# A change to a kernel

A Trainium2 kernel in raw Bass. Each change is traced through the code before it is run; then its result is given, and at the end why.

## The inputs

From the reference program:

~~~python
D_MODEL = 1024
BATCH = 1
SEQ = 512
DEPTH = 1
D_RWKV = D_MODEL
RWKV_HEAD = 64
RWKV_HEADS = D_RWKV // RWKV_HEAD
LORA_W = 64
LORA_A = 64
LORA_G = 128
DECAY_SCALE = math.exp(-0.5)
GN_EPS = 64e-5
D_CONV = D_MODEL
CONV_WIDTH = 31
N_EXPERTS = 64
TOP_K = 8
N_GROUPS = 8
TOPK_GROUPS = 4
D_EXPERT = 256
D_SHARED = 256
ROUTED_SCALE = 2.5
MOE_BLOCK = 1024
N_BRANCH = 2
LN_EPS = 1e-5
RW_SPLITS = (D_RWKV, D_RWKV, D_RWKV, LORA_W, LORA_W, LORA_A, LORA_A, LORA_G)
RW_COLS = sum(RW_SPLITS)
P_TOTAL = RW_COLS + 2 * D_CONV + N_BRANCH * D_MODEL
kernel_name = "hybrid_rwkv7_conformer_moe_encoder"
_drawn_inputs = setup_inputs
def setup_inputs(seed: int = 0) -> dict:
    key = jax.random.key(seed)
    ks = iter(jax.random.split(key, 48))
    L, D, E, F, Fs = DEPTH, D_MODEL, N_EXPERTS, D_EXPERT, D_SHARED
    beta = (8.0 * DEPTH) ** -0.25
    nrm = lambda shape, s: jax.random.normal(next(ks), shape, jnp.float32) * s
    uni = lambda shape, lo, hi: jax.random.uniform(next(ks), shape, jnp.float32, lo, hi)
    gain = lambda shape: 1.0 + nrm(shape, 0.05)
    return {
        "x": nrm((BATCH, SEQ, D), 1.0),
        "c": nrm((BATCH, D), 1.0),
        "ada_w": nrm((L, D, 6 * D), 0.5 * D ** -0.5),
        "ada_b": nrm((L, 6 * D), 0.02),
        "w_in": nrm((L, D, P_TOTAL), D ** -0.5),
        "shift_mu": uni((L, 2, RW_COLS), 0.0, 0.5),
        "w0": uni((L, 2, D_RWKV), -5.0, 1.0),
        "w_up": nrm((L, 2, LORA_W, D_RWKV), 0.1),
        "a0": nrm((L, 2, D_RWKV), 0.2),
        "a_up": nrm((L, 2, LORA_A, D_RWKV), 0.5 * LORA_A ** -0.5),
        "g_up": nrm((L, LORA_G, D_RWKV), LORA_G ** -0.5),
        "k_k": 0.85 + nrm((L, D_RWKV), 0.05),
        "k_a": gain((L, D_RWKV)),
        "r_k": nrm((L, RWKV_HEADS, RWKV_HEAD), 0.1),
        "lnx_w": gain((L, D_RWKV)),
        "lnx_b": nrm((L, D_RWKV), 0.02),
        "conv_w": nrm((L, CONV_WIDTH, D_CONV), CONV_WIDTH ** -0.5),
        "conv_b": nrm((L, D_CONV), 0.02),
        "cnorm_w": gain((L, D_CONV)),
        "cnorm_b": nrm((L, D_CONV), 0.02),
        "cpw_w": nrm((L, D_CONV, D), beta * D_CONV ** -0.5),
        "cpw_b": nrm((L, D), 0.02),
        "gate_b": nrm((L, N_BRANCH, D), 0.1),
        "w_o": nrm((L, D, D), beta * D ** -0.5),
        "ln1_w": gain((L, D)),
        "ln1_b": nrm((L, D), 0.02),
        "router_w": nrm((L, D, E), D ** -0.5),
        "router_b": nrm((L, E), 0.01),
        "exp_gate": nrm((L, E, D, F), D ** -0.5),
        "exp_up": nrm((L, E, D, F), D ** -0.5),
        "exp_down": nrm((L, E, F, D), beta * F ** -0.5),
        "sh_gate": nrm((L, D, Fs), D ** -0.5),
        "sh_up": nrm((L, D, Fs), D ** -0.5),
        "sh_down": nrm((L, Fs, D), beta * Fs ** -0.5),
        "ln2_w": gain((L, D)),
        "ln2_b": nrm((L, D), 0.02),
    }
def setup_inputs(seed=0):
    import zlib
    import numpy as np
    out = dict(_drawn_inputs(seed))
    spreads = {}
    factors = {'lnx_b': 2.804, 'conv_b': 2.867, 'cnorm_b': 3.016, 'ln2_b': 2.943, 'cnorm_w': 2.823}
    for name, (base, spread) in spreads.items():
        noise = np.random.default_rng([zlib.crc32(name.encode()), seed]).standard_normal(out[name].shape)
        drawn = base * np.exp(spread * noise) if base else spread * noise
        out[name] = __import__('jax').numpy.asarray(drawn.astype(out[name].dtype))
    for name, factor in factors.items():
        out[name] = (out[name] * factor).astype(out[name].dtype)
    return out
~~~

## The kernel

This version passes the check below. Parts that the changes do not touch are left out, as marked.

~~~python
from contextlib import ExitStack
import math
import concourse.bass as bass
from concourse import mybir
F32 = mybir.dt.float32
I32 = mybir.dt.int32
F32R = mybir.dt.float32r
ALU = mybir.AluOpType
ACT = mybir.ActivationFunctionType
AX_X = mybir.AxisListType.X
P = 128
T = 512
D = 1024
KC = D // P
TT = T // P
CW = 31
PAD = CW // 2
LN_EPS = 1e-5
RW_COLS = 3 * D + 4 * 64 + 128
# ... lines 20 to 22 left out
def hold(pool, sem, value, held):
    pool.wait_ge(sem, value)
    pool.sem_inc(held, 1)
class Chain:
    def __init__(self, eng, sem, held=None):
        self.eng, self.sem, self.n, self.trip, self.held = eng, sem, 0, 0, held
# ... lines 29 to 33 left out
    def mark(self, ins):
        ins.then_inc(self.sem, 1)
        self.n += 1
    def wait(self, but=0):
        if self.held is None:
            self.eng.wait_ge(self.sem, self.trip + self.n - but)
        else:
            hold(self.eng, self.sem, self.trip + self.n, self.held)
# ... lines 42 to 44 left out
class Scope:
# ... lines 46 to 51 left out
    def sb(self, name, shape, dt=F32):
        return self.ctx.enter_context(self.nc.sbuf_tensor(f"{self.stage}_{name}", list(shape), dt))
    def ps(self, name, shape=(P, 512)):
        return self.ctx.enter_context(self.nc.psum_tensor(f"{self.stage}_{name}", list(shape), F32))
    def sem(self, name):
        self.sems.append(self.nc.alloc_semaphore(f"{self.stage}_{name}"))
        return self.sems[-1]
# ... lines 59 to 63 left out
def scan_masks(nc, g, ch, mlow, mup, mg):
    sum64, mean64, cmask = (g[n] for n in ("sum64", "mean64", "cmask"))
    def keep(ap, base, pattern, mult, op=ALU.is_ge):
# ... lines 67 to 95 left out
    for name, wide in (("mlow", mlow), ("mup", mup)):
        narrow = g[name]
        ch(nc.gpsimd.tensor_tensor(narrow[:], wide[:, 0:below, 0:half], wide[:, 0:below, half:C], ALU.add))
        for at in (C, C + half):
            ch(nc.gpsimd.tensor_tensor(narrow[:], narrow[:], wide[:, 0:below, at:at + half], ALU.add))
# ... lines 101 to 105 left out
def columns(vec, n=KC):
    return vec.rearrange("(k p) -> p k", p=P)
N_COLS, N_PAR = 6, 7
def modulation_and_norm(nc, g, x, c, ada_w, ada_b, shift_mu, conv_w, conv_b, cnorm_w, cnorm_b, cpw_b, gate_b,
                        w0, a0, k_k, k_a, r_k, lnx_w, lnx_b, w_in):
    with ExitStack() as ctx:
        s = Scope(nc, ctx, "mod")
        GROUP = 512
        NG = 2 * D // GROUP
# ... lines 115 to 117 left out
        prow, rrow, cwr = s.sb("prow", [P, P]), s.sb("rrow", [P, P]), g["inb0"][0:CW].rearrange("p a t -> p (a t)")[:, 0:D]
        xs = g["wo0"][:].rearrange("p k n -> p (k n)").rearrange("p (t d) -> p t d", t=TT)
        xn = xs
        ccol = s.sb("ccol", [P, KC])
        bcol = s.sb("bcol", [P, 2, KC])
        mod = s.sb("mod", [P, 2, KC])
# ... lines 124 to 134 left out
        part_done = s.sem("part_done")
        tp = [s.ps(f"tp{i}") for i in range(4)]
        x_in, c_in, w_high = s.sem("x_in"), s.sem("c_in"), s.sem("w_high")
        w_pre = [s.sem(f"w_pre{n}") for n in range(RAW)]
        mod_cols, tp_high, col_done = s.sem("mod_cols"), s.sem("tp_high"), s.sem("col_done")
        aw_in = [s.sem(f"aw_in{i}") for i in range(NG)]
        silu_done, mod_done, var_done, std_done, xn_done, tp_done, tp_used, dve, masks = (s.sem(n) for n in (
            "silu_done mod_done var_done std_done xn_done tp_done tp_used dve masks".split()))
        rows_in, rows_turned, rows_read = s.sem("rows_in"), s.sem("rows_turned"), s.sem("rows_read")
# ... lines 144 to 147 left out
        def _(sp):
            sp.dma_start(ccol[:], columns(c[0])).then_inc(c_in, 16)
            sp.dma_start(xs[:], x[0].rearrange("(n p) d -> p n d", p=P)).then_inc(x_in, 16)
# ... lines 151 to 159 left out
        def _(act):
            def load_rows(to, at, vec):
                n = vec.shape[0]
                act.dma_start(to[at:at + n], vec).then_inc(rows_in, 16)
# ... lines 164 to 168 left out
            for n, vec in enumerate((conv_b, cnorm_w, cnorm_b, cpw_b)):
# ... lines 170 to 172 left out
            load_rows(prow, BIAS_ROW, split(ada_b[0, 0:2 * D]))
# ... lines 174 to 183 left out
            nc.scalar.activation(std[:], mv[:, :, 1], ACT.Sqrt, bias=g["eps"][:, 0:1]).then_inc(std_done, 1)
# ... lines 185 to 197 left out
        def _(pe):
            def turn(k):
                for t in range(TT):
                    ins = nc.tensor.transpose(tp[k % 4][:, t * P:(t + 1) * P], xn[:, t, k * P:(k + 1) * P], g["ident"][:])
                ins.then_inc(tp_done, 1)
# ... lines 203 to 230 left out
            for k in range(4):
                turn(k)
# ... lines 233 to 236 left out
            for k in range(4, KC):
                pe.wait_ge(tp_used, k - 3)
                turn(k)
        @block.vector
        def _(v):
# ... lines 242 to 263 left out
            for t in range(TT):
                for h in range(2):
                    ch.mark(nc.vector.bn_stats(stats[:, t, h, :], xs[:, t, h * 512:(h + 1) * 512]))
# ... lines 267 to 271 left out
            for t in range(TT):
                nc.vector.tensor_scalar(xn[:, t, :], xs[:, t, :], mv[:, t, 0:1], rstd[:, t:t + 1],
# ... lines 274 to 280 left out
            def u_of(h):
                cs = slice(4 * h, 4 * h + 4)
                v.wait_ge(col_done, 2 * (h + 1))
                nc.vector.scalar_tensor_tensor(mod[:, 1, cs], mc[h][:, 4:8], 1.0, bcol[:, 1, cs], ALU.add, ALU.add).then_inc(mod_cols, 1)
                nc.vector.tensor_tensor(mod[:, 0, cs], mc[h][:, 0:4], bcol[:, 0, cs], ALU.add).then_inc(mod_cols, 1)
                v.wait_ge(mod_cols, 2 * (h + 1))
                for k in range(4 * h, 4 * h + 4):
                    v.wait_ge(tp_done, k + 1)
                    nc.vector.tensor_scalar(u1[:, k], tp[k % 4][:], mod[:, 1, k:k + 1], mod[:, 0, k:k + 1],
# ... lines 290 to 312 left out
RAW, SPLIT, BANKS_P, N_ST = 5, 4, 5, 4
MOD_AFTER = list(range(20, 44, 3))
def weight_tile(w_in, cpw_w, n):
# ... lines 316 to 318 left out
    at = TILE0[kind] + i
    return w_in[0].rearrange("(k p) n -> p k n", p=P)[:, :, at * P:(at + 1) * P]
# ... lines 321 to 334 left out
def projections_and_conv(nc, g, ada_w, ada_b, w_in, cpw_w, w_up, a_up):
    with ExitStack() as ctx:
# ... lines 337 to 350 left out
        MG = 4 * D // KC
# ... lines 352 to 362 left out
        bank = [s.ps(f"bank{i}") for i in range(BANKS_P)]
        pstat, pmod, prow = s.ps("pstat"), s.ps("pmod"), s.ps("prow")
        w_at = [s.sem(f"w_at{i}") for i in range(RAW)]
        aw_at = [s.sem(f"aw_at{i}") for i in range(2)]
        stored = [s.sem(f"stored{i}") for i in range(N_ST)]
        taken = [s.sem(f"taken{i}") for i in range(BANKS_P)]
# ... lines 369 to 371 left out
        S = {n: s.sem(n) for n in names}
        keeps = [n for n, (kind, _) in enumerate(TILES) if kind not in ("ha", "hb", "gb")]
        slot_of = {n: (q % N_ST, q // N_ST) for q, n in enumerate(keeps)}
# ... lines 375 to 383 left out
        def _(sp):
# ... lines 385 to 388 left out
            def load_mod(c):
                if c >= 2:
                    sp.wait_ge(S["mod_done"], c - 1)
                sp.dma_start(aw[:, c % 2], ada_w[0, :, 2 * D + c * MG:2 * D + (c + 1) * MG].rearrange("(k p) n -> p k n", p=P)) \
# ... lines 393 to 399 left out
            def load_scan():
# ... lines 401 to 411 left out
                for d in range(2):
                    for w, up in enumerate((w_up, a_up)):
                        sp.dma_start(wst0[HEADS[d if w == 0 else 1 - d], w], up[0, d, :, 0:P]).then_inc(S["wst_in"], 16)
            sp.dma_start(brow[:], ada_b[0, 2 * D:].rearrange("(r p) -> r p", p=MG)).then_inc(S["brow_in"], 16)
            for n in range(RAW, N + RAW + 3):
# ... lines 417 to 429 left out
                if m == N_U:
                    sp.wait_ge(S["mrow_done"], 1)
                    sp.dma_start(g["mod"][0, 2 * D:].rearrange("(r p) -> r p", p=MG), mrow[:]).then_inc(S["mod_out"], 16)
# ... lines 433 to 467 left out
        def _(pe):
            def product(n):
# ... lines 470 to 474 left out
                for k in range(KC):
# ... lines 476 to 479 left out
                    for m, (a, x) in enumerate(((w_hi, u_hi), (w_lo, u_hi), (w_hi, u_lo))):
                        ins = nc.tensor.matmul(bank[b][:], a[:, slot, k], x[:, k], start=(k == 0 and m == 0),
# ... lines 482 to 511 left out
            def low_rank(d):
# ... lines 513 to 519 left out
                for h in range(2):
                    ts = slice(h * T // 2, (h + 1) * T // 2)
                    for w, o in enumerate((pmod, prow)):
# ... lines 523 to 544 left out
        def _(act):
# ... lines 546 to 550 left out
            def evict(n):
                kind, i = TILES[n]
                src, out = bank[n % BANKS_P][:], taken[n % BANKS_P]
                act.wait_ge(S["tile_done"], n + 1)
                if kind == "hb":
                    if i >= 2:
                        wait_taken(act, n - 3)
                    nc.scalar.activation(sg[:, i % 2], src, ACT.Sigmoid).then_inc(out, 1)
                elif kind == "ga":
                    nc.scalar.activation(wait_stored(act, n), src, ACT.Sigmoid, bias=cols[:, 4, i:i + 1]).then_inc(out, 1)
                elif kind == "gb":
                    nc.scalar.activation(gb[:, i], src, ACT.Sigmoid, bias=cols[:, 5, i:i + 1]).then_inc(out, 1)
                elif kind in RKV or kind == "lora":
                    tile = TILE0[kind] + i
                    nc.scalar.activation(wait_stored(act, n), src, ACT.Copy, scale=mu[:, 2, tile:tile + 1]).then_inc(S["base_done"], 1)
# ... lines 566 to 574 left out
            def root():
                act.wait_ge(S["var_done"], 1)
                nc.scalar.activation(rs[:], pstat[:], ACT.Sqrt, bias=g["eps"][:, 0:1]).then_inc(S["std_done"], 1)
            def silu(ks):
                for k in ks:
                    act.wait_ge(S["nrm"], k + 1)
                    nc.scalar.activation(hc[:, k], hc[:, k], ACT.Silu, scale=cols[:, 1, k:k + 1], bias=cols[:, 2, k:k + 1]) \
# ... lines 582 to 588 left out
            def squares_kk():
                act.wait_ge(S["inb_in"], 48)
                act.wait_ge(S["mod_done"], KC)
                nc.scalar.activation(kk0, inb0[:, 1], ACT.Copy, scale=par[:, 0, 4:5]).then_inc(S["kk_done"], 1)
                nc.scalar.activation(sq2, inb0[:, 1], ACT.Square, scale=par[:, 0, 4:5]).then_inc(S["kk_sq"], 1)
# ... lines 594 to 597 left out
            def tanh_parts(d):
                act.wait_ge(S["zw"], 2 * d + 2)
                nc.scalar.activation(tw[d], pmod[:], ACT.Tanh, scale=0.5, bias=par[:, 0, d:d + 1]).then_inc(S["th"], 1)
                nc.scalar.activation(ta[d], prow[:], ACT.Tanh, scale=0.5, bias=par[:, 0, 2 + d:3 + d]).then_inc(S["th"], 1)
            def exps(d):
# ... lines 603 to 608 left out
                nc.scalar.activation(Ls[d], Ls[d], ACT.Exp, scale=-1.0).then_inc(S["exps"], 1)
            for n in range(N):
# ... lines 611 to 620 left out
                if n == 4 * KC:
                    act.wait_ge(S["lora_in"], 64)
                    nc.scalar.activation(lo[:, 2], lo[:, 2], ACT.Sigmoid).then_inc(S["lo_tanh"], 1)
                if n == E_CONV + 2:
                    squares_kk()
                if n == E_CONV + 4:
                    root()
# ... lines 628 to 643 left out
        def _(v):
            ch = Chain(v, S["taps"])
            progress = [0]
            def low(n):
                if n >= SPLIT:
                    v.wait_ge(S["w_high"], n - SPLIT + 1)
                nc.vector.tensor_tensor(w_lo[:, n % SPLIT], w[:, n % RAW], w_hi[:, n % SPLIT].bitcast(F32), ALU.subtract) \
                  .then_inc(S["w_low"], 1)
            def evict(n):
                kind, i = TILES[n]
                src, out = bank[n % BANKS_P], taken[n % BANKS_P]
# ... lines 655 to 669 left out
            def taps(count):
                for _ in range(count):
                    q, at = divmod(progress[0], 2 * CW)
                    j, k = at // 2, 2 * q + at % 2
                    progress[0] += 1
                    if at == 0:
# ... lines 676 to 680 left out
                    else:
                        ch.wait(0 if at == 2 * CW - 1 else 1)
# ... lines 683 to 709 left out
            for n in range(2, SPLIT):
                low(n)
            for n in range(N + 1):
# ... lines 713 to 716 left out
                if SPLIT <= n + 3 < N:
                    low(n + 3)
# ... lines 719 to 742 left out
def constants(nc, g):
    with ExitStack() as ctx:
        s = Scope(nc, ctx, "const")
        ms, done = s.sem("ms"), s.sem("done")
        block = ctx.enter_context(nc.Block())
        @block.gpsimd
        def _(pool):
# ... lines 750 to 754 left out
            nc.gpsimd.memset(g["mean1024"][:], 1.0 / D).then_inc(done, 1)
# ... lines 756 to 761 left out
PAIRS = D // P
# ... lines 763 to 804 left out
def rwkv(nc, g, w_up, a_up, g_up, w_o):
    plan = BankPlan()
    with ExitStack() as ctx:
# ... lines 808 to 821 left out
        GC = g["GC"]
# ... lines 823 to 841 left out
        full = [s.sem(f"full{i}") for i in range(N_BANKS)]
        free = [s.sem(f"free{i}") for i in range(N_BANKS)]
        names = """gst_ready kk_sq kk_done th logw rated scanned edone exps kk_rn normed kb_ready qr_ready masks e0_done start_ready
            ra_ready sx_ready t_full tn_ready tt_ready s_full s_ready ys_done y_full y_read rkk bon_done gm_done cent squared scaled
            merged wo_in vchain pchain""".split()
        S = {n: s.sem(n) for n in names}
        in_ready, wst_ready = ([s.sem(f"{n}{i}") for i in range(2)] for n in ("in_ready", "wst_ready"))
        fin_ready = [s.sem(f"fin_ready{i}") for i in range(3)]
# ... lines 850 to 861 left out
        def after(eng, sem, count):
            if count > 0:
                eng.wait_ge(sem, count)
# ... lines 865 to 878 left out
        def _(sp):
            sp.sem_inc(in_ready[0], 48)
            sp.sem_inc(wst_ready[0], 64)
            def load_inputs(p):
# ... lines 883 to 889 left out
                for d in range(2):
                    for w, up in enumerate((w_up, a_up)):
# ... lines 892 to 925 left out
        def _(pool):
# ... lines 927 to 1011 left out
            def level_masks():
                for d, (low, high) in enumerate(((mlow, mup), (mup, mlow))):
                    last = mj[d][:, STEPS]
                    ch.mark(nc.gpsimd.memset(last, 0.0))
                    for b in range(2):
                        at = side[:, b:b + 1]
                        ch.mark(nc.gpsimd.tensor_scalar(mj[d][:, 0, b], high[:, 0], at, -1.0, ALU.mult, ALU.mult))
                        for twice in range(2):
                            ch.mark(nc.gpsimd.tensor_scalar(mz[d][:, twice, b], high[:, 0], at, -1.0, ALU.mult, ALU.mult))
                        ch.mark(nc.gpsimd.tensor_scalar(mj[d][:, 1:STEPS, b], low[:, 1:STEPS], at, -1.0, ALU.mult, ALU.mult))
# ... lines 1022 to 1053 left out
        def _(pe):
# ... lines 1055 to 1115 left out
            def turn(name, J):
                if not job(J):
                    return
                p, d = divmod(J, 2)
                if name == "TV":
                    pe.wait_ge(in_ready[p % 2], 48 * (p // 2 + 1))
                else:
                    pe.wait_ge(S["qr_ready" if name == "TQ" else "kb_ready"], J + 1)
                o = begin(name, J)
                for i in range(QUAD):
                    ns = slice(2 * i, 2 * i + 2)
                    src = {"TV": inb[p % 2][:, 2, i * P:(i + 1) * P], "TQ": flat(QRI[d][:, 0, ns]), "TK": flat(KB[d][:, 0, ns]),
                           "TB": flat(KB[d][:, 1, ns])}[name]
                    ins = nc.tensor.transpose(o[:, i * P:(i + 1) * P], src, g["ident"][:])
                end(ins, name, J)
# ... lines 1131 to 1140 left out
            def load_start(J):
# ... lines 1142 to 1146 left out
                for c in range(2):
                    for q, src in enumerate((T0s[J % 2], Tts[J % 2])):
# ... lines 1149 to 1195 left out
            def value_sums(J, at):
# ... lines 1197 to 1199 left out
                if at == 0:
# ... lines 1201 to 1208 left out
                of_y, of_s = at, 1 - at
                for i in range(QUAD):
                    for h in range(2):
                        n, c = QUAD * h + i, 2 * i + of_y
                        cs, ks = slice(c * C, (c + 1) * C), HEADS[of_y]
                        ins = add(ybank[HEADS[h], cs], Vtm[ks, n], MKs[d][ks, n, 1], d == 0 and at == 0 and i == 0)
                    for h in range(2):
# ... lines 1216 to 1219 left out
                        ins = add(sbank[HEADS[h], cs], Kt[ks, n], Vtm[ks, n],
                                  at == 0 and i == (0 if order(d)[NCH - 1] != of_s else 1))
                ins.then_inc(S["ys_done"], 1)
            def applied_sums(J, at):
# ... lines 1224 to 1229 left out
                pe.wait_ge(S["ys_done"], 4 * J + 2 + at)
                of_y, of_s = at, 1 - at
# ... lines 1232 to 1242 left out
                ins.then_inc(S["ys_done" if at == 0 else "s_full"], 1)
# ... lines 1244 to 1268 left out
            for p in range(-2, PAIRS + 1):
# ... lines 1270 to 1277 left out
                turn("TQ", J)
                value_sums(J - 1, 1)
                off_product(J, 2)
                turn("TV", J)
# ... lines 1282 to 1302 left out
                turn("TB", J)
                turn("TK", J)
# ... lines 1305 to 1318 left out
                turn("TQ", J + 1)
# ... lines 1320 to 1334 left out
                turn("TB", J + 1)
                step_inverse(J + 1, 5)
                state(J, 6)
                turn("TK", J + 1)
# ... lines 1339 to 1345 left out
        def _(act):
            def squares(p):
# ... lines 1348 to 1351 left out
                nc.scalar.activation(kk[p % 2][:], inb[p % 2][:, 1], ACT.Copy, scale=par[:, p, 4:5]).then_inc(S["kk_done"], 1)
                if ("SS", 2 * p - 2) in plan.place:
                    wait_full(act, "SS", 2 * p - 2)
                nc.scalar.activation(sq2[:], inb[p % 2][:, 1], ACT.Square, scale=par[:, p, 4:5]).then_inc(S["kk_sq"], 1)
            def tanh_parts(q):
# ... lines 1357 to 1362 left out
                nc.scalar.activation(tw[:], o[:, 0], ACT.Tanh, scale=0.5, bias=par[:, p, d:d + 1])
                now_read(nc.scalar.activation(ta[:], o[:, 1], ACT.Tanh, scale=0.5, bias=par[:, p, 2 + d:3 + d]), "ZW", q)
                wait_read(act, "ZW", q)
                act.sem_inc(S["th"], 1)
            def exps(q):
# ... lines 1368 to 1373 left out
                nc.scalar.activation(eN[:], Ls[:], ACT.Exp, scale=-1.0)
# ... lines 1375 to 1400 left out
            def next_state(J, n):
# ... lines 1402 to 1405 left out
                nc.scalar.activation(Sb[:, (n + 1) % 2], sbank[:, c * C:(c + 1) * C], ACT.Copy,
                                     scale=GC[:, J % 4, c:c + 1]).then_inc(S["s_ready"], 1)
# ... lines 1408 to 1417 left out
            def deviation_root(p):
                if pair(p):
                    after(act, S["scaled"], p)
                    now_read(nc.scalar.activation(rstd[:], wait_full(act, "VAR", 2 * p), ACT.Sqrt, bias=g["eps"][:, 1:2]), "VAR", 2 * p)
# ... lines 1422 to 1438 left out
            def copy_values(J):
                if job(J):
# ... lines 1441 to 1443 left out
                    now_read(nc.scalar.activation(W[:, :, 1], middle(o).rearrange("p (n t) -> p n t", n=NCH), ACT.Copy, scale=-1.0), "MV", J)
# ... lines 1445 to 1525 left out
        def _(v):
# ... lines 1527 to 1617 left out
            def merge(p, part):
# ... lines 1619 to 1621 left out
                if part == 0:
                    after(v, S["merged"], p)
                    nc.vector.tensor_tensor(yn[:], yf[p % 2][:], rstd[:], ALU.mult).then_inc(S["scaled"], 1)
                elif part == 1:
                    v.wait_ge(S["bon_done"], p + 1)
                    v.wait_ge(S["scaled"], p + 1)
# ... lines 1628 to 1698 left out
E = 64
# ... lines 1700 to 1709 left out
NBT = E + OVER
BIG = 1e30
NO_ROW = 65536
GRP, GCOLS = 3, 4
FIRST_OWN, OWN = 7, 4
ON_PE = 5
def row_of(vec):
    return vec.partition_broadcast(P)
def mix_and_route(nc, g, x, w_o, ln1_w, ln1_b, router_w, router_b, sh_gate, sh_up, sh_down, exp_gate, exp_up):
    with ExitStack() as ctx:
        s = Scope(nc, ctx, "mix")
        wo = [g["wo0"], s.sb("wo1", [P, KC, 512])]
        rows = s.sb("rows", [P, 5, D])
# ... lines 1723 to 1729 stand in the diff
        rw = s.sb("rw", [P, KC, E])
        rb = s.sb("rb", [P, E])
        shw = s.sb("shw", [P, KC, 2, F_EXP])
        hT = g["u1T"][:, 0:2]
        hs = s.sb("hs", [P, 2, T])
        sc = s.sb("sc", [P, TT, E])
        sel = s.sb("sel", [P, TT, E])
        m8 = s.sb("m8", [P, TT, GROUPS, 8])
        gsx = s.sb("gsx", [P, TT, 12])
        t8 = s.sb("t8", [P, TT, 8])
        gr = s.sb("gr", [P, TT, 12])
        er = s.sb("er", [P, TT, E])
        A = s.sb("A", [P, TT, E])
# ... lines 1743 to 1745 left out
        before = s.sb("before", [P, P])
# ... lines 1747 to 1753 left out
        nb = s.sb("nb", [E, 1])
        nbr = s.sb("nbr", [E, P])
        M = s.sb("M", [E, OVER])
        ci = s.sb("ci", [E, 1])
        spare = [s.ps(f"bank{i}") for i in range(6)]
        bank = spare[0:4] + [g["mixed"][:, 0], g["mixed"][:, 1]] + spare[4:6]
        out_bank = {(0, 0): bank[4], (1, 0): bank[5], (0, 1): bank[0], (1, 1): bank[1],
                    (2, 0): bank[2], (2, 1): bank[3], (3, 0): bank[6], (3, 1): bank[7]}
        (u2_normed, scaled, x_in, rows_in, sh_in, mixed, mix_read, var1, std1, u2_ready, tp_done, tp_read, u2_out, cols_set,
         rt_in, h_done, gate_read, up_read, shd_in, sh_silu, logit, score, sel_done, dve, consts, a_ready,
         pos_done, pos_read, cnt_done, nb_ready, ci_done, m_ready, eb_done, x1_out, pc, acc_sem, row1) = (s.sem(n) for n in (
             """u2_normed scaled x_in rows_in sh_in mixed mix_read var1 std1 u2_ready tp_done tp_read u2_out cols_set
# ... lines 1766 to 1772 stand in the diff
            for q in range(2):
                sp.dma_start(wo[1][:, 4 * q:4 * q + 4], w_o[0][q * 512:(q + 1) * 512, 512:D].rearrange("(k p) n -> p k n", p=P)) \
                  .then_inc(wo_in[q], 16)
            mod = g["mod"][0]
            sp.dma_start(rows[:, 0], row_of(mod[2 * D:3 * D])).then_inc(residual_in, 16)
# ... lines 1778 to 1783 stand in the diff
            sp.dma_start(shw[:, :, 1], sh_up[0].rearrange("(k p) n -> p k n", p=P)).then_inc(sh_in, 16)
            for t in range(TT):
                sp.wait_ge(u2_ready, t + 1)
                sp.dma_start(g["u2d"][t * P:(t + 1) * P], xs[:, t]).then_inc(u2_out, 16)
            sp.wait_ge(mixed, TT)
            raw0 = g["wo0"][:].rearrange("p (w k) n -> p w (k n)", w=2).rearrange("p w (k f) -> p w k f", f=F_EXP)
            for w, weights in enumerate((exp_gate, exp_up)):
                sp.dma_start(raw0[:, w], weights[0, 0].rearrange("(p k) f -> p k f", p=P)).then_inc(expert_in, 16)
            sp.dma_start(g["shd"], sh_down[0].rearrange("(c p) n -> p c n", p=P)).then_inc(shd_in, 16)
            sp.wait_ge(u2_out, 16 * TT)
            sp.wait_ge(shd_in, 16)
            sp.wait_ge(expert_in, 32)
        @block.gpsimd
        def _(pool):
# ... lines 1798 to 1807 left out
            nc.gpsimd.iota(iob[:], pattern=[[1, E]], base=0, channel_multiplier=0,
                           allow_small_or_imprecise_dtypes=True).then_inc(consts, 1)
            nc.gpsimd.iota(place[:], pattern=[[1, P]], base=1, channel_multiplier=0,
                           allow_small_or_imprecise_dtypes=True).then_inc(cols_set, 1)
            for n, step in ((0, 1), (GCOLS, TOP_K)):
                nc.gpsimd.iota(cols[:, :, n], pattern=[[0, TT]], base=0, channel_multiplier=step,
                               allow_small_or_imprecise_dtypes=True).then_inc(cols_set, 1)
                nc.gpsimd.iota(cols[:, :, n + 1], pattern=[[step * P, TT]], base=0, channel_multiplier=0,
                               allow_small_or_imprecise_dtypes=True).then_inc(cols_set, 1)
                nc.gpsimd.memset(cols[:, :, n + 2], -float(NO_ROW)).then_inc(cols_set, 1)
            pool.wait_ge(cols_set, 7)
            nc.gpsimd.tensor_copy(g["place"][:], place[:]).then_inc(consts, 1)
            for q in range(SLOTS):
# ... lines 1821 to 1827 stand in the diff
        def _(pe):
            def mix(t, h, first=0):
                for k in range(first, KC):
                    if (t, h) == (0, 1) and k % 4 == 0:
                        pe.wait_ge(wo_in[k // 4], 16)
                    ins = nc.tensor.matmul(out_bank[t, h][:], g["u1T"][:, k, t * P:(t + 1) * P], wo[h][:, k],
                                           start=(k == 0), stop=(k == KC - 1))
                return ins
            for t in range(2):
                mix(t, 0, KC - 1)
            mix(2, 0)
            for t in range(2):
                mix(t, 1).then_inc(mixed, 1)
# ... lines 1841 to 1864 stand in the diff
                    ins = nc.tensor.matmul(bank[4 + 2 * f + w][:], shw[:, k, w, f * P:(f + 1) * P], u2T[:, k],
                                           start=(k == 0), stop=(k == KC - 1))
                ins.then_inc(h_done, 1)
            for w in range(2):
                shared_up(0, w)
            pe.wait_ge(consts, 4 + SLOTS)
            pe.wait_ge(a_ready, TT)
            for t in range(TT):
                ins = nc.tensor.matmul(bank[2][0:E, 0:1], A[:, t], ones[:, 0:1], start=(t == 0), stop=(t == TT - 1))
            ins.then_inc(cnt_done, 1)
            for t in range(TT):
                o = bank[3][:, t * E:(t + 1) * E]
                for i in range(t):
                    nc.tensor.matmul(o, ones[:], A[:, i], start=(i == 0), stop=False)
                nc.tensor.matmul(o, before[:], A[:, t], start=(t == 0), stop=True).then_inc(pos_done, 1)
            shared_up(1, 0)
            pe.wait_ge(nb_ready, 1)
            nc.tensor.matmul(bank[0][0:E, 0:1], upto[0:E, 0:E], nb[:], start=True, stop=True).then_inc(ci_done, 1)
            shared_up(1, 1)
            pe.wait_ge(m_ready, 1)
            nc.tensor.matmul(bank[1][:, 0:OVER], ones[0:E], M[:], start=True, stop=True)
            nc.tensor.matmul(bank[1][:, E:E + OVER], nbr[:], M[:], start=True, stop=True)
# ... lines 1887 to 1897 stand in the diff
                nc.scalar.activation(hs[:, f], bank[4 + 2 * f][:], ACT.Silu).then_inc(sh_silu, 1)
        @block.vector
        def _(v):
            ch = Chain(v, dve)
            v.wait_ge(residual_in, 16)
            ch(nc.vector.tensor_scalar(rows[:, 0], rows[:, 0], 1.0, None, ALU.add))
            v.wait_ge(x_in, 16)
            def norm(src, dst, n):
                for h in range(2):
                    ch.mark(nc.vector.bn_stats(st[:, h], src[:, h * 512:(h + 1) * 512]))
                ch.wait()
                nc.vector.bn_aggr(mv[:], st[:]).then_inc(var1, 1)
                v.wait_ge(std1, n + 1)
                ch(nc.vector.reciprocal(rstd[:, n:n + 1], rstd[:, n:n + 1]))
                return nc.vector.tensor_scalar(dst, src, mv[:, 0:1], rstd[:, n:n + 1], ALU.subtract, ALU.mult)
            for t in range(TT):
                v.wait_ge(mixed, t + 1)
                for h in range(2):
                    hs_ = slice(h * 512, (h + 1) * 512)
                    nc.vector.tensor_tensor(tmp[:, hs_], out_bank[t, h][:], rows[:, 0, hs_], ALU.mult).then_inc(mix_read, 1)
                v.wait_ge(mix_read, 2 * t + 2)
                ch(nc.vector.scalar_tensor_tensor(xs[:, t], xs[:, t], ALPHA, tmp[:], ALU.mult, ALU.add))
                ch(norm(xs[:, t], tmp[:], 2 * t))
# ... lines 1921 to 1936 stand in the diff
                v.wait_ge(score, t + 1)
                ch(nc.vector.tensor_tensor(sel[:, t], sc[:, t], rb[:], ALU.add))
                for q in range(GROUPS):
                    ch.mark(nc.vector.max(m8[:, t, q], sel[:, t, q * PER_GROUP:(q + 1) * PER_GROUP]))
                ch.wait()
                ch(nc.vector.tensor_tensor(gsx[:, t, 4:12], m8[:, t, :, 0], m8[:, t, :, 1], ALU.add))
                ch(nc.vector.max(t8[:, t], gsx[:, t]))
                ch(nc.vector.match_replace(gr[:, t], t8[:, t], gsx[:, t], -BIG))
                ch(nc.vector.tensor_scalar(gr[:, t], gr[:, t], -BIG / 2, -BIG, ALU.is_gt, ALU.mult))
                gv = gr[:, t, 4:12].unsqueeze(2).broadcast_to([P, GROUPS, PER_GROUP])
                ch(nc.vector.tensor_tensor(sel[:, t].rearrange("p (q n) -> p q n", q=GROUPS),
                                           sel[:, t].rearrange("p (q n) -> p q n", q=GROUPS), gv, ALU.add))
                ch(nc.vector.max(t8[:, t], sel[:, t]))
# ... lines 1950 to 1952 left out
                ch(nc.vector.tensor_tensor(wgt[:, t], sc[:, t], A[:, t], ALU.mult))
# ... lines 1954 to 1957 left out
            def shared_product(f):
                v.wait_ge(h_done, 2 * f + 2)
                v.wait_ge(sh_silu, f + 1)
                nc.vector.tensor_tensor(hT[:, f], hs[:, f], bank[5 + 2 * f][:], ALU.mult).then_inc(up_read, 1)
# ... lines 1962 to 1964 left out
            for j in range(3):
                ch.mark(nc.vector.tensor_scalar(cnt[:, j:j + 1], bank[2][0:E, 0:1], float(P * (j + 1)), None, ALU.is_gt))
# ... lines 1967 to 1969 left out
            for t in range(TT):
                v.wait_ge(pos_done, TT)
                nc.vector.scalar_tensor_tensor(g["pos"][:, :, t], bank[3][:, t * E:(t + 1) * E], 1.0, A[:, t],
# ... lines 1973 to 1983 left out
            ch(nc.vector.tensor_copy(ci[:], bank[0][0:E, 0:1]))
# ... lines 1985 to 1989 left out
            ch.mark(nc.vector.tensor_scalar(g["table"][0:1, E:NBT], bank[1][0:1, 0:OVER], float(E - 1), None, ALU.min))
            ch.mark(nc.vector.tensor_scalar(g["table"][0:1, NBT:NBT + 1], bank[1][0:1, P:P + 1], float(E - 1), None, ALU.add))
            ch(nc.vector.tensor_tensor(g["c0"][:, E:NBT], place[:, 0:OVER], bank[1][:, E:E + OVER], ALU.subtract))
            ch(nc.vector.tensor_scalar(g["c0"][:, E:NBT], g["c0"][:, E:NBT], float(P), None, ALU.mult))
def moe(nc, g, exp_gate, exp_up, exp_down, ln2_w, ln2_b):
    with ExitStack() as ctx:
# ... lines 1996 to 2000 left out
        wd = [s.sb(f"wd{p}", [P, 2, D]) for p in range(SLOTS)]
        xg = [s.sb(f"xg{p}", [P, D]) for p in range(SLOTS)]
        x_hi, x_lo = (s.sb(n, [P, KC, P], F32R) for n in ("x_hi", "x_lo"))
        S_ = s.sb("S", [P, TT, P], BF16)
# ... lines 2005 to 2007 left out
        y = [s.sb(f"y{p}", [P, D]) for p in range(SLOTS)]
# ... lines 2009 to 2015 left out
        g_in, u_in, d_in, gathered, scattered = ([s.sem(f"{n}{p}") for p in range(SLOTS)] for n in (
            "g_in", "u_in", "d_in", "gathered", "scattered"))
        (s_built, i_done, i_ready, x_zero, x_turned, x_high, x_split, w_high, w_split, h_done, silu_done, hm_done,
         h_turned, h_read, d_done, y0_read, y1_read, dch, held, rows_in) = (s.sem(n) for n in (
# ... lines 2020 to 2037 left out
        def _(sp):
# ... lines 2039 to 2062 left out
            for n, vec in enumerate((g["mod"][0][5 * D:6 * D], ln2_w[0], ln2_b[0])):
# ... lines 2064 to 2111 left out
        def _(pe):
# ... lines 2113 to 2125 left out
            def hidden(b, p):
                pe.wait_ge(x_split, 2 * b + 2)
                pe.wait_ge(hm_done, b + 1)
                for k in range(KC):
                    if k % 2 == 0:
                        pe.wait_ge(w_split, 4 * b + k // 2 + 1)
                    for n, (a, w) in enumerate(((x_hi, w_hi), (x_hi, w_lo), (x_lo, w_hi))):
# ... lines 2133 to 2148 left out
            for sem in (hm_done, y0_read, y1_read):
                pe.sem_inc(sem, 1)
# ... lines 2151 to 2176 left out
        def _(act):
# ... lines 2178 to 2195 left out
            def read_y(b, q, n):
# ... lines 2197 to 2199 left out
                nc.scalar.activation(y[q][:, 0:512], pY[0][:], ACT.Copy, scale=val[:, bass.ds(b, 1), 2]).then_inc(y0_read, 1)
# ... lines 2201 to 2220 left out
        def _(v):
            ch = Chain(v, dch)
            def match(b, q):
                e = expert(v, b)
                ch.mark(nc.vector.tensor_copy(g["rhs"][:, q, :, FIRST_OWN:FIRST_OWN + OWN], g["own"][:, e].rearrange("p a t c -> p (a t) c")))
                ch(nc.vector.tensor_scalar(pos[:], g["pos"][:, e].rearrange("p a t -> p (a t)"),
                                           g["c0"][:, bass.ds(b, 1)], None, ALU.subtract))
                for t in range(TT):
                    ins = nc.vector.tensor_scalar(S_[:, t], g["place"][:], pos[:, t:t + 1], None, ALU.is_equal)
                    if t < TT - 1:
                        ch.mark(ins)
                ch.wait()
                ins.then_inc(s_built, 1)
            def rows(b, q):
                v.wait_ge(i_done, b + 1)
                ch(nc.vector.tensor_reduce(val[:, bass.ds(b, 1)].rearrange("p a c -> p (a c)"), pI[:, 0:GRP * GCOLS].rearrange("p (a c) -> p a c", a=GRP), AX_X, ALU.add))
                nc.vector.tensor_scalar(idx[q][:], val[:, bass.ds(b, 1), 0], float(NO_ROW), None, ALU.add).then_inc(i_ready, 1)
            def low(b, p):
                for c in range(4):
                    ks = slice(2 * c, 2 * c + 2)
                    v.wait_ge(w_high, 4 * b + c + 1)
                    nc.vector.tensor_tensor(w_lo[p][:, ks].rearrange("p k w f -> p w k f"), raw[p][:, :, ks],
                                            w_hi[p][:, ks].rearrange("p k w f -> p w k f").bitcast(F32), ALU.subtract) \
                      .then_inc(w_split, 1)
            def x_low(b):
                for h in range(2):
                    v.wait_ge(x_high, 2 * b + h + 1)
                    nc.vector.tensor_tensor(x_lo[:, 4 * h:4 * h + 4], pX[h][:].rearrange("p (k t) -> p k t", k=4),
                                            x_hi[:, 4 * h:4 * h + 4].bitcast(F32), ALU.subtract).then_inc(x_split, 1)
            def product(b):
                v.wait_ge(silu_done, b + 1)
                nc.vector.tensor_tensor(hm[:], hs[:], pH[:, F_EXP:2 * F_EXP], ALU.mult).then_inc(hm_done, 1)
            def read_y(b, q, n):
                v.wait_ge(scattered[q], 16 * n + 16)
# ... lines 2255 to 2266 stand in the diff
                low(1, 1)
                product(0)
                x_low(1)
                rows(3, 1)
            def body(b, p, i):
                ch.enter(b - 1, 7)
                match(b + 3, 1 - p)
                low(b + 1, 1 - p)
                product(b)
                x_low(b + 1)
                rows(b + 3, 1 - p)
                read_y(b - 1, 1 - p, i + (p - 1))
                assert ch.n - ch.start == ch.length, ch.n - ch.start
# ... lines 2280 to 2289 left out
def last_norm(nc, g, out):
    with ExitStack() as ctx:
        s = Scope(nc, ctx, "last")
        rows = g["last_rows"]
        yb = s.sb("yb", [P, TT, TOP_K, D])
# ... lines 2295 to 2298 left out
        bank = [s.ps(f"bank{i}") for i in range(8)]
        (normed, scaled, last_ready, var_done, std_done, ready, out_ready, stored, dve, summed, paired) = (s.sem(n) for n in (
            "normed scaled last_ready var_done std_done ready out_ready stored dve summed paired").split())
        yb_in = [s.sem(f"yb_in{n}") for n in range(2 * TT)]
# ... lines 2303 to 2317 left out
        def _(pe):
            for t in range(TT):
                for h in range(2):
                    for f in range(2):
                        nc.tensor.matmul(bank[2 * t + h][:], g["u1T"][:, f, t * P:(t + 1) * P],
                                         g["shd"][:, f, h * 512:(h + 1) * 512], start=(f == 0), stop=False)
            for t in range(TT):
                pe.wait_ge(yb_in[2 * t], 16)
                for h in range(2):
                    for k in range(ON_PE):
                        ins = nc.tensor.matmul(bank[2 * t + h][:], g["ident"][:], yb[:, t, k, h * 512:(h + 1) * 512],
# ... lines 2329 to 2331 left out
        def _(act):
            for t in range(TT):
                act.wait_ge(var_done, t + 1)
                nc.scalar.activation(rstd[:, t:t + 1], mv[:, t, 1:2], ACT.Sqrt, bias=g["eps"][:, 0:1]).then_inc(std_done, 1)
                act.wait_ge(ready, t + 1)
                nc.scalar.activation(acc[:, t], acc[:, t], ACT.Identity, scale=rstd[:, t:t + 1], bias=shift[:, t:t + 1]) \
                  .then_inc(normed, 1)
        @block.vector
        def _(v):
            ch = Chain(v, dve)
            for t in range(TT):
# ... lines 2343 to 2348 left out
                for h in range(2):
                    v.wait_ge(summed, 2 * t + h + 1)
                    hs = slice(h * 512, (h + 1) * 512)
                    ch.mark(nc.vector.tensor_tensor(acc[:, t, hs], acc[:, t, hs], bank[2 * t + h][:], ALU.add))
                ch.wait()
                ch(nc.vector.tensor_tensor(acc[:, t], acc[:, t], rows[:, 0], ALU.mult))
                ch(nc.vector.scalar_tensor_tensor(acc[:, t], g["x1"][:, t], ALPHA, acc[:, t], ALU.mult, ALU.add))
# ... lines 2356 to 2365 left out
            ch(nc.vector.tensor_tensor(acc[:, t], acc[:, t], rows[:, 1], ALU.mult))
            nc.vector.tensor_tensor(acc[:, t], acc[:, t], rows[:, 2], ALU.add).then_inc(last_ready, 1)
        @block.gpsimd
        def _(pool):
            def shift_rows(t):
                pool.wait_ge(normed, t + 1)
                nc.gpsimd.tensor_tensor(acc[:, t], acc[:, t], rows[:, 1], ALU.mult).then_inc(scaled, 1)
                pool.wait_ge(scaled, t + 1)
                nc.gpsimd.tensor_tensor(acc[:, t], acc[:, t], rows[:, 2], ALU.add).then_inc(out_ready, 1)
# ... lines 2375 to 2383 left out
def hybrid_encoder_layer(nc, a, out):
    with ExitStack() as ctx:
        ctx.enter_context(nc.allow_non_contiguous_dma("columns of parameters"))
        def sb(name, shape, dt=F32):
            return ctx.enter_context(nc.sbuf_tensor(name, shape, dt))
# ... lines 2389 to 2397 left out
        for name, shape in (("mod", (1, MODS * D)), ("rkv", (3, KC, P, T)), ("lora", (3, P, T)), ("gate", (2, KC, P, T)),
                            ("yb", (KC, P, T)), ("u2d", (T, D)), ("ybuf", (T * TOP_K, D))):
            g[name] = nc.dram_tensor(f"scratch_{name}", shape, F32, kind="Internal").ap()
        with ExitStack() as until_mixed:
            with ExitStack() as until_scan:
# ... lines 2403 to 2410 left out
                pre, at = g["pre"], 0
                for name, shape in (("QRI0", (3, NCH, C)), ("QRI1", (3, NCH, C)), ("KB0", (2, NCH, C)), ("KB1", (2, NCH, C)),
                                    ("kd", (2, T)), ("sq", (T,)), ("kk0", (T,))):
                    size = math.prod(shape)
                    part = pre[:, at:at + size]
                    g[name] = (part if len(shape) == 1 else part.rearrange("p (a b) -> p a b", a=shape[0]) if len(shape) == 2 else
                               part.rearrange("p (n a c) -> p n a c", n=shape[0], a=shape[1]))
                    at += size
# ... lines 2419 to 2427 left out
                g["mixed"] = until_mixed.enter_context(nc.psum_tensor("mixed", [P, 2, 512], F32))
                rwkv(nc, g, *[a[n] for n in ("w_up", "a_up", "g_up", "w_o")])
            g["shd"] = g["u1T"][:, 4:8].rearrange("p (c k) t -> p c (k t)", c=2)
            g["x1"] = sb("x1", [P, TT, D])
# ... lines 2432 to 2439 left out
        g["last_rows"] = sb("last_rows", [P, 3, D])
        moe(nc, g, *[a[n] for n in ("exp_gate", "exp_up", "exp_down", "ln2_w", "ln2_b")])
        last_norm(nc, g, out)
def kernel(**inputs):
# ... lines 2444 to 2452 left out
    out = nc.dram_tensor("out", (1, T, D), F32, kind="ExternalOutput").ap()
# ... lines 2454 to 2456 left out
~~~

## The check

Each version is built for the chip and then run in the instruction-level simulator with its race detector on. The run must end, and the outputs must be finite and agree with the reference within bounds. A version can fail by a data race, a semaphore race, a deadlock, NaN or inf, wrong values, a read of memory that it has not written, or a refusal by the build. The simulator fills memory that was never written with NaN and refuses most reads of bytes that still belong to an earlier tile.

## Change 1, to the kernel above

~~~diff
--- before.py
+++ after.py
@@ -1723,7 +1723,8 @@
         xs = s.sb("x", [P, TT, D])
         u2T = s.sb("u2T", [P, KC, T])
         tmp = s.sb("tmp", [P, D])
-        u2n = s.sb("u2n", [P, 2, D])
+        u2n = s.sb("u2n", [P, 3, D])
+        uc = s.sb("uc", [P, 2, KC])
         st = s.sb("st", [P, 2, 6])
         mv = s.sb("mv", [P, 2])
         rstd = s.sb("rstd", [P, 2 * TT])
@@ -1766,7 +1767,7 @@
          rt_in h_done gate_read up_read shd_in sh_silu logit score sel_done dve consts a_ready
          pos_done pos_read cnt_done nb_ready ci_done m_ready eb_done x1_out pc acc_sem row1""").split())
         wo_in = [s.sem(f"wo_in{q}") for q in range(2)]
-        residual_in, expert_in = s.sem("residual_in"), s.sem("expert_in")
+        residual_in, expert_in, uc_in, uc_ready = (s.sem(n) for n in ("residual_in", "expert_in", "uc_in", "uc_ready"))
         block = ctx.enter_context(nc.Block())
         @block.sync
         def _(sp):
@@ -1778,6 +1779,8 @@
             sp.dma_start(xs[:], x[0].rearrange("(n p) d -> p n d", p=P)).then_inc(x_in, 16)
             for n, vec in enumerate((ln1_w[0], ln1_b[0], mod[4 * D:5 * D], mod[3 * D:4 * D])):
                 sp.dma_start(rows[:, 1 + n], row_of(vec)).then_inc(rows_in, 16)
+            for n, at in enumerate((4, 3)):
+                sp.dma_start(uc[:, n], columns(mod[at * D:(at + 1) * D])).then_inc(uc_in, 16)
             sp.dma_start(rw[:], router_w[0].rearrange("(k p) n -> p k n", p=P)).then_inc(rt_in, 16)
             sp.dma_start(rb[:], row_of(router_b[0])).then_inc(rt_in, 16)
             sp.dma_start(shw[:, :, 0], sh_gate[0].rearrange("(k p) n -> p k n", p=P)).then_inc(sh_in, 16)
@@ -1821,7 +1824,7 @@
                 nc.gpsimd.tensor_copy(g["rhs"][:, q], cols[:]).then_inc(consts, 1)
             for t in range(TT):
                 pool.wait_ge(u2_normed, t + 1)
-                nc.gpsimd.tensor_tensor(xs[:, t], u2n[:, t % 2], rows[:, 3], ALU.mult).then_inc(scaled, 1)
+                nc.gpsimd.tensor_tensor(xs[:, t], u2n[:, t % 3], rows[:, 3], ALU.mult).then_inc(scaled, 1)
                 pool.wait_ge(scaled, t + 1)
                 nc.gpsimd.tensor_tensor(xs[:, t], xs[:, t], rows[:, 4], ALU.add).then_inc(u2_ready, 1)
         @block.tensor
@@ -1841,24 +1844,34 @@
             mix(2, 1).then_inc(mixed, 1)
             mix(3, 0)
             mix(3, 1).then_inc(mixed, 1)
-            pe.wait_ge(mix_read, 2 * TT)
-            for t in range(TT):
-                pe.wait_ge(u2_ready, t + 1)
+            def turn(t):
+                pe.wait_ge(u2_normed, t + 1)
+                pe.wait_ge(mix_read, 4)
                 for h in range(2):
                     n = 2 * t + h
                     if n >= 2:
-                        pe.wait_ge(tp_read, n - 1)
+                        pe.wait_ge(tp_read, 4 * (n - 1))
                     for k in range(4):
-                        ins = nc.tensor.transpose(bank[n % 2][:, k * P:(k + 1) * P], xs[:, t, (4 * h + k) * P:(4 * h + k + 1) * P],
+                        ins = nc.tensor.transpose(bank[n % 2][:, k * P:(k + 1) * P], u2n[:, t % 3, (4 * h + k) * P:(4 * h + k + 1) * P],
                                                   g["ident"][:])
                     ins.then_inc(tp_done, 1)
-            pe.wait_ge(tp_read, 2 * TT)
-            pe.wait_ge(rt_in, 32)
-            for t in range(TT):
+            def scores(t):
+                pe.wait_ge(tp_read, 8 * (t + 1))
+                pe.wait_ge(rt_in, 32)
+                pe.wait_ge(mix_read, 6)
                 for k in range(KC):
                     ins = nc.tensor.matmul(bank[2][:, t * E:(t + 1) * E], u2T[:, k, t * P:(t + 1) * P], rw[:, k],
                                            start=(k == 0), stop=(k == KC - 1))
                 ins.then_inc(logit, 1)
+            turn(0)
+            turn(1)
+            turn(2)
+            scores(0)
+            scores(1)
+            scores(2)
+            turn(3)
+            scores(3)
+            pe.wait_ge(mix_read, 2 * TT)
             pe.wait_ge(sh_in, 32)
             def shared_up(f, w):
                 for k in range(KC):
@@ -1887,11 +1900,26 @@
             nc.tensor.matmul(bank[1][:, P:P + 1], nbr[:], ones[0:E, 0:1], start=True, stop=True).then_inc(eb_done, 1)
         @block.scalar
         def _(act):
-            for n in range(2 * TT):
+            def root(n):
                 act.wait_ge(var1, n + 1)
                 nc.scalar.activation(rstd[:, n:n + 1], mv[:, 1:2], ACT.Sqrt, bias=g["eps"][:, 0:1]).then_inc(std1, 1)
+            def scale_turned(t):
+                for h in range(2):
+                    n = 2 * t + h
+                    act.wait_ge(tp_done, n + 1)
+                    for k in range(4 * h, 4 * h + 4):
+                        nc.scalar.activation(u2T[:, k, t * P:(t + 1) * P], bank[n % 2][:, (k % 4) * P:(k % 4 + 1) * P], ACT.Identity,
+                                             scale=uc[:, 0, k:k + 1], bias=uc[:, 1, k:k + 1]).then_inc(tp_read, 1)
+            for n in range(2):
+                root(n)
+            act.wait_ge(uc_ready, 1)
+            for t in range(1, TT):
+                root(2 * t)
+                root(2 * t + 1)
+                scale_turned(t - 1)
+            scale_turned(TT - 1)
             for t in range(TT):
-                act.wait_ge(logit, TT)
+                act.wait_ge(logit, t + 1)
                 nc.scalar.activation(sc[:, t], bank[2][:, t * E:(t + 1) * E], ACT.Sigmoid).then_inc(score, 1)
             for f in range(2):
                 act.wait_ge(h_done, 2 * f + 1)
@@ -1921,16 +1949,14 @@
                 if t == 0:
                     v.wait_ge(rows_in, 64)
                     ch.mark(nc.vector.tensor_scalar(rows[:, 3], rows[:, 3], 1.0, None, ALU.add))
+                    v.wait_ge(uc_in, 32)
+                    nc.vector.tensor_scalar(uc[:, 0], uc[:, 0], 1.0, None, ALU.add).then_inc(uc_ready, 1)
                 ch(nc.vector.tensor_tensor(tmp[:], tmp[:], rows[:, 1], ALU.mult))
                 ch(nc.vector.tensor_tensor(g["x1"][:, t], tmp[:], rows[:, 2], ALU.add))
-                if t >= 2:
-                    v.wait_ge(u2_ready, t - 1)
-                norm(g["x1"][:, t], u2n[:, t % 2], 2 * t + 1).then_inc(u2_normed, 1)
-            for n in range(2 * TT):
-                t, h = n // 2, n % 2
-                v.wait_ge(tp_done, n + 1)
-                nc.vector.tensor_copy(u2T[:, 4 * h:4 * h + 4, t * P:(t + 1) * P],
-                                      bank[n % 2][:].rearrange("p (k t) -> p k t", k=4)).then_inc(tp_read, 1)
+                if t >= 3:
+                    v.wait_ge(u2_ready, t - 2)
+                    v.wait_ge(tp_done, 2 * (t - 2))
+                norm(g["x1"][:, t], u2n[:, t % 3], 2 * t + 1).then_inc(u2_normed, 1)
             v.wait_ge(rt_in, 32)
             v.wait_ge(consts, 4 + SLOTS)
             for t in range(TT):
@@ -2255,12 +2281,13 @@
                 v.wait_ge(d_done, 2 * b + 6)
                 ch.mark(nc.vector.tensor_scalar(sidx[q][:], val[:, bass.ds(b, 1), 1], float(NO_ROW), None, ALU.add))
                 nc.vector.tensor_scalar(y[q][:, 512:D], pY[1][:], val[:, bass.ds(b, 1), 2], None, ALU.mult).then_inc(y1_read, 1)
-            for b in range(2):
-                match(b, b)
-                rows(b, b)
+            match(0, 0)
+            rows(0, 0)
+            low(0, 0)
+            match(1, 1)
+            rows(1, 1)
+            x_low(0)
             match(2, 0)
-            low(0, 0)
-            x_low(0)
             rows(2, 0)
             def first():
                 match(3, 1)
~~~

### Trace

1. Hunks in order.
   - `u2n` goes from 2 to 3 slots; `uc` [P, 2, KC] is new.
   - Semaphores `uc_in` and `uc_ready` are new.
   - SP adds two column loads of `mod` into `uc`.
   - Pool reads `u2n[:, t % 3]`.
   - PE replaces its loops with `turn(t)` (banks 0 and 1, source `u2n`) and `scores(t)` (bank 2), and moves the `mix_read` waits.
   - ACT gets `root`, `scale_turned` (banks 0/1 into `u2T`), and sigmoids that wait `logit, t + 1`.
   - DVE adds one to `uc[:, 0]`, has new guards for `u2n`, and loses the `u2T` copies.
   - In `moe`, the DVE prologue is reordered.

2. Space and operands. `u2n` grows by 4096 bytes per partition and `uc` adds 64; the total cannot be formed from the printed lines. `uc[:, n]` is [P, 8], and `columns(mod[...])` gives element (p, k) = mod[k*128+p], which matches `u2T[:, k]` with feature k*128+p on the partition. n=0 takes chunk 4 (scale) and n=1 takes chunk 3 (shift), as `rows` 3 and 4 do. ScalarE may read PSUM and takes [P,1] scale and bias operands. The arithmetic agrees with the old path: transpose(u2n)*(1+s)+b.

3. Is `uc` read before it is ready? DVE waits `uc_in, 32`, the full count of two DMAs, then adds 1 and increments `uc_ready` on the instruction itself. ACT waits `uc_ready, 1` before any `scale_turned`. The increment is issued at t=0 before norm 1, so ACT's `root(1)`, which precedes its wait, is no obstacle.

4. Slots of `u2n`. t=0,1,2 use slots 0,1,2; t=3 rewrites slot 0. Its readers are Pool's multiply for t=0, closed by `u2_ready` >= 1, and PE's two groups of transposes, closed by `tp_done` >= 2. Pool's and PE's reads start only at `u2_normed` >= t+1. No overlap remains.

5. Banks 0 and 1 against the mix. `out_bank` puts (0,1) in bank 0 and (1,1) in bank 1. `turn(0)` waits `mix_read, 4`, met only after DVE has read (0,0), (0,1), (1,0), (1,1). Bank 2 holds (2,0) and `scores` waits 6, reached after t=2. Banks 4 to 7 are taken by `shared_up` after `mix_read, 8`. These early starts are ordered.

6. Reuse of banks 0 and 1. Turn n waits `tp_read` 4*(n-1): n=2 waits 4 (all four activations of n=0), n=5 waits 16 (through n=3), n=7 waits 24 (through n=5). Each equals the last read of group n-2. ACT reads the group n bank only at `tp_done` n+1. The two engines then work on opposite banks.

7. Can the three queues lock?
   - ACT: root 0, 1, `uc_ready`, root 2, 3, scale 0, root 4, 5, scale 1, root 6, 7, scale 2, scale 3, sigmoids.
   - PE `turn(0)` needs DVE's t=1 mix reads and `u2_normed` 1, both reachable once roots 0 and 1 are done.
   - `turn(2)` needs `tp_read` 12 and 16 from scale 1, which follows root 5; DVE reaches norm 5 without the transposes of `turn(1)` and `turn(2)`.
   - DVE's t=3 waits `tp_done` 2 and `u2_ready` 1, both produced by t=0 work.
   - `scores(2)` needs 24 from scale 2 after root 7; DVE gives that without `scores`.
   - `turn(3)` needs `u2_normed` 4, and `scores(3)` needs `tp_read` 32 from scale 3. The order completes.

8. Is bank 2 safe between PE and ACT? `scores(t)` writes `bank[2][:, t * E:(t + 1) * E]`, all four t in one 2 KiB bank (256 of 512 columns), over all 128 partitions. The sigmoid reads the same bank and partitions. The old wait was `logit, TT`, so no router matmul into the bank was left. The new wait is `logit, t + 1`.
   - PE: `scores(0)`, `scores(1)`, `scores(2)`, `turn(3)`, then `scores(3)`. When `turn(3)` is done, `logit` is 3.
   - ACT: the last activation of `scale_turned(3)` raises `tp_read` to 32. The next ACT instruction is sigmoid 0, whose wait `logit >= 1` is already met; sigmoids 1 and 2 are free too.
   - PE: `scores(3)` waits `tp_read, 32`, exactly that same event. With `rt_in` 32 and `mix_read` 6 met, eight matmuls start writing columns 192..255 of bank 2.

   Thus sigmoids 0 to 2 directly follow the activation whose increment releases the matmuls of `scores(3)`, with nothing ordering one after the other. The Trainium skill page on PSUM states that a TensorE write and a ScalarE read of one bank and quadrant at once raise `PSUM_COLLISION`, disjoint columns included. Only sigmoid 3 is ordered, by `logit, 4`.

9. Does another wait close it? `rt_in` and `mix_read` in `scores(3)` come from DMAs and DVE. `score` is waited on only by DVE. The PE wait on `a_ready` comes after `scores(3)`. No line holds PE for the sigmoids or the sigmoids for `scores(3)`. The column ranges are disjoint, so the values could still be right; the conflict is of the bank.

10. The `moe` prologue. `S_` is rewritten by `match(1)` after `rows(0)`, hence after `i_done` 1, and by `match(2)` after `rows(1)`. `rhs` slot 0 is rewritten after `rows(0)`. The danger is `x_low(0)` now ahead of `match(2)`: if PE's prologue forms index 2 before turning x for block 0, the queues would lock. PE's and ACT's prologue lines are left out, so this remains undecided. It also lies after `mix_and_route`.

11. Weighing. The bank 2 overlap is present in the dependency order on every schedule, and practically simultaneous because the sigmoids directly follow the activation whose increment releases PE. It comes before the possible lock in `moe`. The forecast is that the race detector reports a PSUM bank conflict between the router matmuls of t=3 and the first sigmoids.

Verdict before the run: it fails with a data race (chance of passing: 10 in 100).

### Result

The version failed with a data race.

~~~text
PsumBankConflict: PSUM bank conflict (core 0): PE WRITE(mix_bank2) and the earlier Activation READ(mix_bank2) both use PSUM bank 4, partitions 0-31, and nothing orders them: the earlier instruction is Activation instruction #885 and engine PE is only synchronized with Activation instructions through #882.
Prior Instruction I-14269 : ACT Activation wait:S[mix_logit]>=3 out=[dt.float32@mix_sc_set+128:[[256, 128], [1, 64]]] in=[dt.float32@mix_bank2_set+128:[[512, 128], [1, 64]], 0, 1, 0] func=ActivationFunctionType.Sigmoid  update:S[mix_score]++1
Current Instruction I-14141 :  PE Matmult wait:S[mix_mix_read]>=6 out=[dt.float32@mix_bank2_set+192:[[512, 128], [1, 64]]] in=[dt.float32@mix_rw_set:[[512, 128], [1, 64]], dt.float32@mix_u2T_set+384:[[4096, 128], [1, 128]]] start_tensor_calc=True stop_tensor_calc=False tile_size=(128, 128) tile_position=(0, 0) 
~~~

## Trying a fix

Step 8 found this fault: Activation #885, sigmoid 2 waiting `mix_logit` >= 3, against `scores(3)` writing `mix_bank2` from column 192; PE knows Activation through #882 only. `act.wait_ge(logit, t + 1)` is the line at fault; every sigmoid must follow all four logits, hence `TT`.

~~~diff
--- before.py
+++ after.py
@@ -1920,5 +1920,5 @@
             scale_turned(TT - 1)
             for t in range(TT):
-                act.wait_ge(logit, t + 1)
+                act.wait_ge(logit, TT)
                 nc.scalar.activation(sc[:, t], bank[2][:, t * E:(t + 1) * E], ACT.Sigmoid).then_inc(score, 1)
             for f in range(2):
~~~

With `logit` at 4, every router matmul into bank 2 has ended before a sigmoid reads it. `scores(3)` needs only `tp_read` 32, raised before the sigmoids, so no cycle arises; the later count matmul follows `a_ready`. No space or count changes. The risk left is the `moe` prologue: `x_low(0)` now precedes `match(2, 0)`, and if the left-out PE prologue wants block 2 first, the queues lock. Chance of passing: 73 in 100.

The patched version deadlocked.

~~~text
DeadlockException: Deadlock detected!
simulate(): machine quiescent with 33 timeline(s) still parked — deadlock:
  core 0 I-14831: parked on SemWait { wait: SyncWait { sync_type: semaphore, id: 114, ant_name: Some("moe_x_turned"), wait_mode: sem_ge_imm, wait_value: Some(2), wait_reg: None }, receive_overhead_ns: 8 }
  core 0 I-14971: parked on DeviceAcquire { device: Engine { engine: PE, component: WAIT_STAGE }, role: OTHER, parts: DeviceParts { mask: 65535, mode: 0 } }
  core 0 I-14971: parked on SemWait { wait: SyncWait { sync_type: semaphore, id: 110, ant_name: Some("moe_s_built"), wait_mode: sem_ge_imm, wait_value: Some(3), wait_reg: None }, receive_overhead_ns: 29 }
  core 0 I-14972: parked on DeviceAcquire { device: Engine { engine: PE, component: WAIT_STAGE }, role: OTHER, parts: DeviceParts { mask: 65535, mode: 0 } }
[cut]
~~~

### A second try, on top of the first

The first fault is gone: the run passes the router, and a second fault of the change, hidden until then, shows in `moe`. The cut message has I-14971 of PE parked on `moe_s_built` >= 3 and I-14831 parked on `moe_x_turned` >= 2. Only `match(2, 0)` makes the third `s_built`, and the change put `x_low(0)` before it. `x_low(0)` waits `x_high` up to 2, which likely follows `x_turned`, raised by PE; PE's in-order queue stands at the wait for 3. DVE thus waits for PE and PE for DVE. A repair is to put `match(2, 0)` ahead of `x_low(0)`, as before the change. `low(0, 0)` may stay early: PE asking for 3 implies that `match(1, 1)`, which follows it, likely ran.

~~~diff
--- before.py
+++ after.py
@@ -2287,6 +2287,6 @@
             match(1, 1)
             rows(1, 1)
+            match(2, 0)
             x_low(0)
-            match(2, 0)
             rows(2, 0)
             def first():
~~~

`match(2, 0)` raises `s_built` to 3 with no wait on the turned x, so PE moves on and `x_low(0)` gets its `x_high`. `S_` and slot 0 of `rhs` are rewritten after `rows(1, 1)`, hence after `i_done` 2. `rows(2, 0)` stays last, as in the passing kernel. No count changes. What remains is a race or an order in the unprinted `moe` lines that early `low(0, 0)` might touch; the deadlocked run got past it. Chance of passing: 88 in 100.

The patched version passed the check.

The run confirms both edits together; the patched version was not run on a chip. Both faults are cured; given up are the per-tile sigmoid waits and the early `x_low(0)`. "every sigmoid must follow all four logits" is too strong: `scores(3)` could wait on `score` 3 instead. "needs only `tp_read` 32" omits `rt_in` and `mix_read`, both met. Try 2 guessed at left-out PE and ACT lines.

## Why change 1 failed

The deciding rule is in the message and in the Trainium skill's PSUM page: two engines may not use one bank and quadrant together, even at disjoint columns. Before the change `act.wait_ge(logit, TT)` protected the bank. By that page a chip would raise error 1004 where they overlap, and the reader mostly gets wrong data.

The second rule: an in-order queue may not wait for an event that another queue reaches only after this queue's later work. `x_low(0)` ahead of `match(2, 0)` broke it.

The trace in hindsight. The forecast was right. Step 8 decided it, and step 9, which found no other wait, holds as well. The sigmoid in the message is one of those that step 8 named.

Step 10 named the danger in `moe` and left it open because PE's and ACT's prologue lines are left out. The first failing run stopped in `mix_and_route`. With that fault mended, the next run deadlocked in `moe`, and the patched version, which differs from it only by `match(2, 0)` ahead of `x_low(0)`, passed. That settles the open point: the change held two faults, and the race hid the lock.

To carry over. When a wait for a whole set of matmuls (`logit, TT`) becomes a wait per item, check whether the items share a PSUM bank and a quadrant of 32 partitions. If they do, and the writer and the reader are on different engines, the writer of a later item needs an order against the reader of an earlier one, even at disjoint columns. When a prologue is reordered on one engine, check it against the order in which the other in-order queues ask for its results.
